# A change to a kernel

A Trainium2 kernel in raw Bass. Each change is traced through the code before it is run; then its result is given, and at the end why.

## The inputs

From the reference program:

~~~python
D_MODEL = 1024
BATCH = 1
SEQ = 256
DEPTH = 2
HEAD_DIM = 64
BRANCH_DIM = 512
CONV_CH = BRANCH_DIM
CONV_K = 3
ATT_HEADS = BRANCH_DIM // HEAD_DIM
ATT_DIM = ATT_HEADS * HEAD_DIM
RWKV_HEADS = BRANCH_DIM // HEAD_DIM
RWKV_DIM = RWKV_HEADS * HEAD_DIM
DECAY_LORA = 64
AAA_LORA = 64
GATE_LORA = 128
N_BRANCH = 3
MIX_DIM = CONV_CH + ATT_DIM + RWKV_DIM
MOBA_BLOCK = 256
MOBA_TOPK = 3
MOBA_Q_CHUNK = 32
ROPE_THETA = 10000.0
D_FF = 2816
N_EXPERTS = 8
EXPERT_TOPK = 2
MOE_ROWS = 256
LN_EPS = 1e-5
GN_EPS = 64e-5
DN_ALPHA = (2 * DEPTH) ** 0.25
DN_BETA = (8 * DEPTH) ** -0.25
N_DENSE = (DEPTH + 1) // 2
N_MOE = DEPTH // 2
IN_SPLITS = [CONV_CH] * 3 + [ATT_DIM] * 3 + [RWKV_DIM] * 3 + [DECAY_LORA, AAA_LORA, GATE_LORA] + [D_MODEL] * N_BRANCH
P_TOTAL = sum(IN_SPLITS)
SHIFT_DIM = 3 * RWKV_DIM + DECAY_LORA + AAA_LORA + GATE_LORA
kernel_name = "hybrid_conv_moba_rwkv7_deepnorm_moe"
_drawn_inputs = setup_inputs
def setup_inputs(seed: int = 0) -> dict:
    key = jax.random.key(seed)
    ks = jax.random.split(key, 32)
    n = lambda i, shape, s: jax.random.normal(ks[i], shape, jnp.float32) * s
    L = DEPTH
    return {
        "x": n(0, (BATCH, SEQ, D_MODEL), 1.0),
        "w_in": n(1, (L, D_MODEL, P_TOTAL), D_MODEL ** -0.5),
        "conv_w": n(2, (L, CONV_K, CONV_CH), CONV_K ** -0.5),
        "shift_mu": jax.random.uniform(ks[3], (L, SHIFT_DIM), jnp.float32),
        "decay_w0": jax.random.uniform(ks[4], (L, RWKV_DIM), jnp.float32, -4.0, 0.5),
        "decay_w2": n(5, (L, DECAY_LORA, RWKV_DIM), 0.1 * DECAY_LORA ** -0.5),
        "aaa_a0": n(6, (L, RWKV_DIM), 0.1),
        "aaa_w2": n(7, (L, AAA_LORA, RWKV_DIM), AAA_LORA ** -0.5),
        "gate_w2": n(8, (L, GATE_LORA, RWKV_DIM), GATE_LORA ** -0.5),
        "k_k": 1.0 + n(9, (L, RWKV_DIM), 0.1),
        "k_a": 1.0 + n(10, (L, RWKV_DIM), 0.1),
        "r_k": n(11, (L, RWKV_HEADS, HEAD_DIM), 0.1),
        "gn_g": 1.0 + n(12, (L, RWKV_DIM), 0.1),
        "gn_b": n(13, (L, RWKV_DIM), 0.02),
        "w_branch": n(14, (L, MIX_DIM, D_MODEL), BRANCH_DIM ** -0.5),
        "w_out": n(15, (L, D_MODEL, D_MODEL), D_MODEL ** -0.5 * DN_BETA),
        "ln1_g": 1.0 + n(16, (L, D_MODEL), 0.1),
        "ln1_b": n(17, (L, D_MODEL), 0.02),
        "ln2_g": 1.0 + n(18, (L, D_MODEL), 0.1),
        "ln2_b": n(19, (L, D_MODEL), 0.02),
        "ffn_w_gate": n(20, (N_DENSE, D_MODEL, D_FF), D_MODEL ** -0.5),
        "ffn_w_up": n(21, (N_DENSE, D_MODEL, D_FF), D_MODEL ** -0.5),
        "ffn_w_down": n(22, (N_DENSE, D_FF, D_MODEL), D_FF ** -0.5 * DN_BETA),
        "router_w": n(23, (N_MOE, D_MODEL, N_EXPERTS), D_MODEL ** -0.5),
        "moe_w_gate": n(24, (N_MOE, N_EXPERTS, D_MODEL, D_FF), D_MODEL ** -0.5),
        "moe_w_up": n(25, (N_MOE, N_EXPERTS, D_MODEL, D_FF), D_MODEL ** -0.5),
        "moe_w_down": n(26, (N_MOE, N_EXPERTS, D_FF, D_MODEL), D_FF ** -0.5 * DN_BETA),
    }
def setup_inputs(seed=0):
    import zlib
    import numpy as np
    out = dict(_drawn_inputs(seed))
    spreads = {}
    factors = {'decay_w2': 8.0, 'aaa_a0': 5.771, 'k_k': 8.0, 'k_a': 2.775, 'gn_g': 3.312, 'gn_b': 8.0}
    for name, (base, spread) in spreads.items():
        noise = np.random.default_rng([zlib.crc32(name.encode()), seed]).standard_normal(out[name].shape)
        drawn = base * np.exp(spread * noise) if base else spread * noise
        out[name] = __import__('jax').numpy.asarray(drawn.astype(out[name].dtype))
    for name, factor in factors.items():
        out[name] = (out[name] * factor).astype(out[name].dtype)
    return out
~~~

## The kernel

This version passes the check below. Parts that the changes do not touch are left out, as marked.

~~~python
import math
from contextlib import ExitStack
import numpy as np
import concourse.bass as bass
from concourse import mybir
F32 = mybir.dt.float32
F32R = mybir.dt.float32r
I32 = mybir.dt.int32
U32 = mybir.dt.uint32
ALU = mybir.AluOpType
ACT = mybir.ActivationFunctionType
AX = mybir.AxisListType
P = 128
# ... lines 14 to 16 left out
NT = T // P
L = 2
HD = 64
# ... lines 20 to 29 left out
LEVELS = 7
C_ID, C_BLK, C_ROT, C_SI, C_LEV = 0, P, 2 * P, 3 * P, 5 * P
C_COS = C_LEV + LEVELS * P
C_SIN = C_COS + T
C_END = C_SIN + T
# ... lines 35 to 42 left out
SEGMENTS = (("lora", 4608, 1, 1), ("rkv", 3072, 6, 6), ("conv", 0, 6, 6), ("gate0", 4864, 4, 4), ("branch0", 0, 2, 4),
            ("qkv", 1536, 6, 6), ("gate1", 6912, 4, 4), ("branch1", 2, 2, 4),
            ("gate2", 5888, 4, 4), ("branch2", 1, 2, 4), ("out", 0, 4, 0))
UNIT0 = {s[0]: sum(x[2] for x in SEGMENTS[:i]) for i, s in enumerate(SEGMENTS)}
JOB0 = {s[0]: sum(x[3] for x in SEGMENTS[:i]) for i, s in enumerate(SEGMENTS)}
MIX_UNITS = sum(s[2] for s in SEGMENTS)
MIX_JOBS = sum(s[3] for s in SEGMENTS)
# ... lines 50 to 59 left out
LAST = ((2, 0), (0, 0), (1, 0), (1, 1), (2, 0))
# ... lines 61 to 66 left out
    earlier = [y for y in range(x) if place_of(y) == place_of(x)]
# ... lines 68 to 70 left out
def layer_unit(l):
    return l * (MIX_UNITS + FFN_UNITS)
TIMELINE = (
    ("units", "lora", 0, 1), ("units", "rkv", 0, 1),
    ("shift", 6), ("lora_in",),
    ("units", "rkv", 1, 2), ("shift", 0), ("lora_w", 0), ("rate_w", 0),
    ("units", "rkv", 2, 3), ("decay", 0), ("shift", 1), ("lora_a", 0), ("rate_a", 0),
    ("spill",), ("units", "rkv", 3, 4), ("shift", 2), ("ksq", 0), ("exps", 0), ("ss", 0), ("knorm", 0),
    ("units", "rkv", 4, 5), ("shift", 3), ("kk", 0),
    ("units", "rkv", 5, 6), ("shift", 4), ("prep", 0),
# ... lines 81 to 104 stand in the diff
)
def trunk(nc, x, x_t, w_in, w_branch, w_out, w2, gate_w2, par, const, const_att, const_moe, ln_gb,
          router, ffn_gate, ffn_up, ffn_down, moe_gate, moe_up, moe_down, out):
    ctx = ExitStack()
    with ctx:
        place = {"at": -(-nc.sbuf_base // 64) * 64}
        def sb_at(name, shape, offset, dt=F32):
            return nc.alloc_sbuf_tensor_at(name, shape, dt, offset=offset)
        def sb(name, shape, dt=F32):
            t = sb_at(name, shape, place["at"], dt)
            place["at"] += -(-4 * math.prod(shape[1:]) // 32) * 32
            return t
# ... lines 117 to 123 left out
        xtok_at = place["at"]
        merged = sb("merged", [P, KD, T])
        xtok = sb_at("xtok", [P, NT, D], xtok_at)
        cst = sb("cst", [P, C_END])
        prm = sb("prm", [P, L, NPAR])
# ... lines 129 to 134 stand in the diff
        sgate = sb("sgate", [P, KD, T])
        t1, t2, t3, t4, t6, td = (sb(f"t_{n}", [P, 2, T]) for n in ("a", "r", "k", "g", "b", "d"))
# ... lines 137 to 145 stand in the diff
        s_s = sb("s_s", [P, 2, P])
        assert place["at"] <= nc.sbuf_usable_end, (place["at"], nc.sbuf_usable_end)
        end_of_sbuf = place["at"]
        dsh = sb_at("dsh", [P, 14, T], sc_at + 4 * 2 * D)
        place["at"] = sc_at
# ... lines 151 to 175 left out
        W = [nc.alloc_psum_tensor(f"W{i}", [P, 512], F32) for i in range(3)]
        Y = [nc.alloc_psum_tensor(f"Y{i}", [P, 512], F32) for i in range(4)]
        E = nc.alloc_psum_tensor("E", [P, 512], F32)
        spill = nc.dram_tensor("x_spill", (T, D), F32, kind="Internal").ap()
        ident = cst[:, C_ID:C_ID + P]
        blk = cst[:, C_BLK:C_BLK + P]
        rot = cst[:, C_ROT:C_ROT + P]
# ... lines 183 to 191 stand in the diff
            return prm[:, l, PAR[name] + i:PAR[name] + i + 1]
        S = {}
        def sem(name):
            if name not in S:
                S[name] = ctx.enter_context(nc.semaphore(name))
            return S[name]
# ... lines 198 to 205 left out
        w_used = sem("w_used")
        def wait_jobs(eng, jobs):
            for b in range(3):
                eng.wait_ge(bank_free[b], (jobs - b + 2) // 3)
        def chained(eng, name):
            s, n = sem(name), [0]
            def link(ins):
                n[0] += 1
                ins.then_inc(s, 1)
                eng.wait_ge(s, n[0])
# ... lines 216 to 218 left out
        def _(sp):
# ... lines 220 to 250 left out
            for l in range(L):
                for kind, where, n, _ in SEGMENTS:
# ... lines 253 to 263 left out
                    else:
                        for q in range(n):
                            load_cols(u + q, 0, w_in[l], where + 256 * q)
                            if u + q == 1:
                                sp.dma_start(prm[:], par).then_inc(sem("prm_full"), 16)
                                sp.dma_start(cst[:], const).then_inc(sem("cst_full"), 16)
# ... lines 270 to 274 left out
            def expert_loads(u, cold):
                def load_tile(x, e, c, src, k):
                    pl = place_of(x)
                    back, y = tile_before(x)
# ... lines 279 to 323 left out
        def _(pe):
# ... lines 325 to 328 left out
            def unit_ready(u, i=0):
                pe.wait_ge(lo_done, u + 1 + 3 * i)
            def job_bank(j, i=0):
                if j >= 3:
                    pe.wait_ge(bank_free[j % 3], j // 3 + i)
                return tiles(W[j % 3][:])
# ... lines 335 to 353 stand in the diff
                pe.wait_ge(sem("o_lo_ready"), 3 * l + b + 1)
                wh, wl = (w[u % 3][:].rearrange("p (k c) -> p k c", k=BT) for w in (w_hi, w_lo))
                for h in range(2):
                    bank = job_bank(j + h)
                    for m in range(2):
                        c = slice((2 * h + m) * P, (2 * h + m + 1) * P)
                        for k in range(BT):
                            last = mm3(bank[:, m, :], (wh[:, k, c], wl[:, k, c]), (o_hi[:, k, :], o_lo[:, k, :]),
                                       k == 0, k == BT - 1)
                    last.then_inc(w_used if h else sem("half_done"), 1)
            def out_unit(l, q, u):
# ... lines 365 to 367 left out
                for t in range(NT):
                    tk = slice(t * P, (t + 1) * P)
                    for k in range(2):
                        kk = 2 * q + k
# ... lines 372 to 378 left out
            def units(l, kind, a, b):
                u0, j0 = layer_unit(l) + UNIT0[kind], l * MIX_JOBS + JOB0[kind]
                if kind == "out":
                    for q in range(a, b):
                        out_unit(l, q, u0 + q).then_inc(w_used, 1)
# ... lines 384 to 389 left out
            def transpose(out_ap, in_ap):
                return nc.tensor.transpose(out_ap, in_ap, ident)
# ... lines 392 to 396 left out
            def lora_w(l, p):
                n = 2 * l + p
                if n == 0:
                    pe.wait_ge(sem("cst_full"), 16)
# ... lines 401 to 406 left out
            def lora_a(l, p):
                pe.wait_ge(sem("rate_w_ready"), 2 * l + p + 1)
                lora_map(l, p, 1)
            def ss(l, p):
# ... lines 411 to 414 left out
            def tok(l, p):
# ... lines 416 to 430 left out
            def scores(l, p):
                n = 2 * l + p
                pe.wait_ge(sem("decayed_ready"), n + 1)
                pe.wait_ge(sem("tok_ready"), n + 1)
                pe.wait_ge(sem("bonus_ready"), n + 1)
                for u in range(8):
                    c, h = divmod(u, 4)
                    bank = Y[(1 + u) % 4]
                    if u >= 4:
                        pe.wait_ge(sem("score_ready"), 8 * n + u - 3)
                    rhs = ar[:, h, c].rearrange("p s t -> p (s t)")
# ... lines 442 to 478 stand in the diff
                    last = nc.tensor.matmul(Y[0][:, hc], sc[:, 4 * c + h, 2, :], vtok[:, c, hc], start=True, stop=c == 0)
                    if c:
                        last = nc.tensor.matmul(Y[0][:, hc], ar[:, h, 1, 0, :], s_s[:, m, half], start=False, stop=True)
# ... lines 482 to 488 stand in the diff
                    for m in range(2):
                        mc = slice(m * P, (m + 1) * P)
                        nc.tensor.matmul(Y[3][:, mc], bktok[:, 0, mc], u_s[:, 2 * m:2 * m + 2, :].rearrange("p a b -> p (a b)"),
                                         start=True, stop=False)
                        last = nc.tensor.matmul(Y[3][:, mc], bktok[:, 1, mc], vtok[:, 0, mc], start=False, stop=True)
# ... lines 494 to 504 left out
            def finish(l, p):
# ... lines 506 to 517 left out
            def rope(l, s):
                wait_jobs(pe, l * MIX_JOBS + JOB0["qkv"] + s + 1)
# ... lines 520 to 523 left out
            def heads(l):
# ... lines 525 to 529 left out
            def att_scores(l):
                pe.wait_ge(sem("qp_zero"), l + 1)
                pe.wait_ge(sem("qp_ready"), l + 1)
                for h in range(8):
                    bank = tiles(Y[(2 + h) % 4][:], 4)
# ... lines 535 to 541 left out
            def probs_t(l):
# ... lines 543 to 549 left out
            def att_out(l):
                for h in range(8):
                    pe.wait_ge(sem("pt_ready"), 8 * l + h + 1)
                    o = tiles((E if h < 4 else Y[3])[:])[(h % 2) * HD:(h % 2 + 1) * HD, (h // 2) % 2, :]
                    hc = slice(h * HD, (h + 1) * HD)
# ... lines 555 to 565 left out
            def gate_up(u, i, f, nt, fresh=None):
# ... lines 567 to 570 left out
                bank = tiles(W[odd][:])
# ... lines 572 to 579 left out
                last.then_inc(w_used, 1)
# ... lines 581 to 586 left out
            def down(u, i, g, nt, first, final):
# ... lines 588 to 599 left out
                last.then_inc(w_used, 1)
# ... lines 601 to 615 left out
            def select_rows(half):
                for k in range(4):
                    kk = slice((4 * half + k) * P, (4 * half + k + 1) * P)
# ... lines 619 to 622 left out
            def experts(u, q):
# ... lines 624 to 626 left out
                def project(bank, x, e, ks, n, c=0):
# ... lines 628 to 631 left out
                    last.then_inc(w_used, 1)
# ... lines 633 to 656 left out
                def down_half(x, e, m, half, first=False, final=False, c=0):
# ... lines 658 to 665 left out
                    last.then_inc(w_used, 1)
# ... lines 667 to 714 left out
                head(0, CHUNKS * q)
                with pe.Fori(0, NE - 1) as e:
# ... lines 717 to 723 stand in the diff
                    if name in handlers:
                        handlers[name](l, *args)
# ... lines 726 to 753 left out
        def _(act):
            link = chained(act, "act_chain")
            A = nc.scalar.activation
            def split_hi(u, i=0):
                act.wait_ge(raw_full[u % 3], UD * (u // 3 + 1 + i))
                if u >= 3:
                    act.wait_ge(w_used, u - 2 + 3 * i)
                A(w_hi[u % 3][:], raw[u % 3][:], ACT.Copy).then_inc(hi_done, 1)
            def split_expert(u, x, e, n, c=0):
                act.wait_ge(landed[place_of(x)], full_at(x, n) + 16 * c)
                act.wait_ge(w_used, u + FFN_UNITS * e + x - 2 + 6 * c)
                A(w_hi[(u + x) % 3][:], landing(place_of(x))[:], ACT.Copy).then_inc(hi_done, 1)
            def out_of_bank(kind, q, u, j):
                act.wait_ge(w_used, u + 1)
                dst = {"lora": rkvl[:, 12:14, :], "rkv": rkvl[:, 2 * q:2 * q + 2, :], "conv": share[:, 2 * q:2 * q + 2, :],
                       "qkv": share[:, 2 * q:2 * q + 2, :]}.get(kind, sgate[:, (2 * q) % KD:(2 * q) % KD + 2, :])
                A(dst, tiles(W[j % 3][:]), ACT.Sigmoid if kind.startswith("gate") else ACT.Copy)\
# ... lines 771 to 780 stand in the diff
                        if u0 + q + 2 >= MOE_U0:
                            split_expert(MOE_U0, u0 + q + 2 - MOE_U0, 0, 0)
                        else:
                            split_hi(u0 + q + 2)
                    return
                for q in range(a, b):
# ... lines 787 to 792 stand in the diff
                    act.dma_start(spill.rearrange("(n p) d -> p n d", p=P), xtok[:]).then_inc(sem("spilled"), 16)
            def lora_in(l):
                act.wait_ge(sem("lora_shifted"), l + 1)
                link(A(rkvl[0:64, 12, :], rkvl[0:64, 12, :], ACT.Tanh))
                A(rkvl[:, 13, :], rkvl[:, 13, :], ACT.Sigmoid).then_inc(sem("lora_in_ready"), 1)
            def rate_w(l, p):
# ... lines 799 to 807 left out
            def rate_a(l, p):
# ... lines 809 to 812 left out
            def exps(l, p):
# ... lines 814 to 816 left out
                A(t3[:], t2[:], ACT.Exp, scale=KAPPA).then_inc(sem("act_t3"), 1)
                act.wait_ge(sem("act_t3"), n + 1)
                A(t2[:], t2[:], ACT.Exp, scale=-KAPPA)
                A(state_decay[p], state_decay[p], ACT.Exp, scale=-KAPPA).then_inc(sem("exp_ready"), 1)
            def knorm(l, p):
                act.wait_ge(sem("ss_done"), 2 * l + p + 1)
                A(td[:].rearrange("p m t -> p (m t)"), E[:], ACT.Sqrt).then_inc(sem("knorm_ready"), 1)
            def tok(l, p):
# ... lines 825 to 845 stand in the diff
                A(fin2.rearrange("p m t -> p (m t)"), Y[1][:], ACT.Sqrt, bias=small[:, 8:9], scale=1.0 / HD)\
                    .then_inc(sem("gn_sd_ready"), 1)
            def heads(l):
# ... lines 849 to 854 left out
                for h in range(2):
                    rows = slice(h * HD, (h + 1) * HD)
# ... lines 857 to 862 left out
            def softmax(l, half):
# ... lines 864 to 870 left out
            def probs_t(l):
                for h in range(8):
                    act.wait_ge(sem("pt_done"), 8 * l + h + 1)
                    A(pr[:, h, :, :].rearrange("p s q -> p (s q)"), Y[h % 3][:, 0:3 * P], ACT.Copy).then_inc(sem("pt_ready"), 1)
            def att_out(l):
                act.wait_ge(w_used, layer_unit(l) + UNIT0["branch1"] + 2)
                act.wait_ge(sem("att_done"), 2 * l + 1)
                A(o_hi[:, 0:2, :], tiles(E[:]), ACT.Copy).then_inc(sem("o_half_ready"), 1)
                act.wait_ge(sem("att_done"), 2 * l + 2)
                A(o_hi[:, 2:4, :], tiles(Y[3][:]), ACT.Copy).then_inc(sem("o_hi_ready"), 1)
                act.wait_ge(sem("o_lo_ready"), 3 * l + 3)
                act.dma_start(gb[:], ln_gb[2 * l]).then_inc(sem("gb_full"), 16)
            def osplit(l, b):
# ... lines 884 to 888 left out
                act.wait_ge(w_used, layer_unit(l) + (UNIT0["branch0"] + 2 if b else 0))
                A(o_hi[:], src[:, 0:BT, :], ACT.Copy).then_inc(sem("o_hi_ready"), 1)
            def msplit(l, half):
                for q in (2 * half, 2 * half + 1):
                    act.wait_ge(sem("gated"), 8 * l + 4 + q + 1)
                    c = slice(2 * q, 2 * q + 2)
                    A(x_hi[:, c, :], merged[:, c, :], ACT.Copy).then_inc(sem("mhi_ready"), 1)
# ... lines 896 to 910 left out
            def ln_split(m):
                for k in range(4):
                    act.wait_ge(sem("xf_ready"), 4 * m + k + 1)
                    A(x_hi[:, 2 * k:2 * k + 2, :], xf[:, 2 * k:2 * k + 2, :], ACT.Copy).then_inc(sem("x_hi_ready"), 1)
            def silu(f, nt, used):
                odd, f = f
                act.wait_ge(w_used, used)
                if not isinstance(f, int) or f >= 2:
                    act.wait_ge(sem("hid_ready"), f - 1)
                A(sil[:, odd, 0:nt, :], tiles(W[odd][:])[:, 0:nt, 0:P], ACT.Silu).then_inc(sem("silu_ready"), 1)
            def hid_hi(g, nt, used):
                act.wait_ge(sem("ht_done"), g + 1)
                act.wait_ge(w_used, used)
                A(o_hi[:, 0:2, 0:nt * P], tiles(W[2][:])[:, :, 0:nt * P], ACT.Copy).then_inc(sem("hhi_ready"), 1)
# ... lines 925 to 949 left out
            def experts(u, q, cold):
                def used(x, e, c=0):
                    return u + FFN_UNITS * e + x + 1 + 6 * c
                def sil_of(x, e, m, c=0, n=512):
                    act.wait_ge(w_used, used(x, e, c))
                    if not isinstance(m, int) or m >= 1:
                        act.wait_ge(sem("hid_made"), m)
                    A(sil[:].rearrange("p a t c -> p (a t c)")[:, 0:n], W[0][:, 0:n], ACT.Silu).then_inc(sem("sil_made"), 1)
                def turned_hi(m, n=4, free=None):
                    act.wait_ge(sem("turned"), m + 1)
                    if free is not None:
                        act.wait_ge(w_used, free)
                    A(o_hi[:, 0:n, 0:P], tiles(W[2][:], 4)[:, 0:n, :], ACT.Copy).then_inc(sem("turned_hi"), 1)
                def chunk(e, n, m, x, c=0, first=False):
                    split_expert(u, x + 2, e, n, c)
                    split_expert(u, x + 3, e, n, c)
                    if first:
                        act.wait_ge(sem("selt_done"), n + 1)
                        A(selt[:], E[:, 0:T], ACT.Copy).then_inc(sem("selt_ready"), 1)
# ... lines 969 to 973 left out
                def expert(e, follow):
# ... lines 975 to 984 left out
                    if follow:
                        act.wait_ge(w_used, used(TAIL + 1, e))
# ... lines 987 to 992 left out
                    act.wait_ge(w_used, used(TAIL + 4, e))
# ... lines 994 to 1013 left out
            for k in range(4):
                c = slice(2 * k, 2 * k + 2)
                act.wait_ge(sem(f"x_full{k}"), 16)
                A(x_hi[:, c, :], xf[:, c, :], ACT.Copy).then_inc(sem("x_hi_ready"), 1)
            act.dma_start(w2_s[:], w2[0]).then_inc(sem("w2_full"), 16)
            act.dma_start(gw2_s[:], gate_w2[0]).then_inc(sem("gw2_full"), 16)
# ... lines 1020 to 1027 stand in the diff
                    if name in handlers:
                        handlers[name](l, *args)
                ln_scale(2 * l)
                if l == 0:
                    split_hi(MIX_UNITS + 2)
# ... lines 1033 to 1042 left out
            A(facc[0:NE, 0, 0:T], Y[0][0:NE, 0:T], ACT.Copy).then_inc(sem("router_ready"), 1)
            act.wait_ge(sem("top_ready"), 1)
            A(route[:, :, R_EXP:R_EXP + 1], route[:, :, R_EXP:R_EXP + 1], ACT.Exp).then_inc(sem("gexp_ready"), 1)
# ... lines 1046 to 1053 left out
        def _(pool):
            link = chained(pool, "pool_chain")
            def scale_xtok(m, t):
# ... lines 1057 to 1059 left out
                last = nc.gpsimd.tensor_tensor(xtok[:, t, :], xtok[:, t, :], gb[:, 1, :], ALU.add)
# ... lines 1061 to 1064 left out
            nc.gpsimd.memset(small[:], 0.0).then_inc(sem("pool_zero"), 1)
            pool.wait_ge(sem("pool_zero"), 1)
# ... lines 1067 to 1072 stand in the diff
        @block.vector
        def _(dve):
            link = chained(dve, "dve_chain")
            V = nc.vector
            def mark(ins, name, value):
                ins.then_inc(sem(name), 1)
                dve.wait_ge(sem(name), value)
            def split_lo(u, i=0):
                dve.wait_ge(hi_done, u + 1 + 3 * i)
                V.tensor_tensor(w_lo[u % 3][:], raw[u % 3][:], w_hi[u % 3][:].bitcast(F32), ALU.subtract)\
                    .then_inc(lo_done, 1)
# ... lines 1084 to 1087 left out
            def units(l, kind, a, b):
                u0, j0 = layer_unit(l) + UNIT0[kind], l * MIX_JOBS + JOB0[kind]
                for q in range(a, b):
                    if u0 + q + 2 >= MOE_U0:
                        split_expert(MOE_U0, u0 + q + 2 - MOE_U0, 0)
                    else:
# ... lines 1094 to 1099 stand in the diff
                    if b == 0 and l:
                        dve.wait_ge(sem("spilled"), 16)
                for h in range(2):
                    if h == 0:
                        dve.wait_ge(sem("half_done"), 2 * (3 * l + b) + q + 1)
                    else:
                        dve.wait_ge(w_used, u + 1)
# ... lines 1107 to 1109 left out
                    V.tensor_tensor(dst, tiles(W[(j + h) % 3][:]), sgate[:, ft, :], ALU.mult).then_inc(free, 1)
# ... lines 1111 to 1114 left out
            def shift(l, q):
                wait_jobs(dve, l * MIX_JOBS + (JOB0["lora"] if q == 6 else JOB0["rkv"] + q) + 1)
# ... lines 1117 to 1126 left out
            def conv(l, half):
                if half == 0:
                    wait_jobs(dve, l * MIX_JOBS + JOB0["gate0"])
# ... lines 1130 to 1141 left out
            def decay(l, p):
# ... lines 1143 to 1151 left out
                half = small[:, 0:4]
# ... lines 1153 to 1155 left out
            def ksq(l, p):
# ... lines 1157 to 1160 left out
            def kk(l, p):
# ... lines 1162 to 1165 left out
            def prep(l, p):
# ... lines 1167 to 1183 left out
            def decayed(l, p):
                n = 2 * l + p
                if n == 0:
                    dve.wait_ge(sem("ar_zero"), 1)
                arv = ar[:].rearrange("p (m h) c s t -> p m h c s t", h=2)
                for s, src in ((0, t1), (1, t2)):
                    for h in range(2):
                        rows = slice(h * HD, (h + 1) * HD)
                        last = V.tensor_copy(arv[rows, :, h, :, s, :], src[rows].rearrange("p m (c t) -> p m c t", c=NT))
                mark(last, "decayed_ready", n + 1)
            def bonus(l, p):
                n = 2 * l + p
# ... lines 1196 to 1203 stand in the diff
                    dve.wait_ge(sem("xtok_ready"), 2)
                si = cst[:, C_SI:C_SI + 2 * P].unsqueeze(1).to_broadcast([P, 2, 2 * P])
                for u in range(8):
# ... lines 1207 to 1230 stand in the diff
                mark(V.tensor_copy(g_s[:].rearrange("p a b -> p (a b)"), Y[0][:, 0:256]), "g_ready", 2 * n + c + 1)
                dve.wait_ge(sem("u_done"), 2 * n + c + 1)
                mark(V.tensor_copy(u_s[:].rearrange("p a b -> p (a b)"), Y[1][:, 0:256]), "u_ready", 2 * n + c + 1)
                if c == 0:
                    dve.wait_ge(sem("s_done"), n + 1)
                    mark(V.tensor_tensor(s_s[:], tiles(Y[3][:, 0:256]), state_decay[p].unsqueeze(2).to_broadcast([P, 2, P]),
                                         ALU.mult), "s_ready", n + 1)
            def finish(l, p):
# ... lines 1239 to 1255 left out
            def rope(l, s):
# ... lines 1257 to 1262 left out
            def heads(l):
# ... lines 1264 to 1267 left out
            def att_scores(l):
# ... lines 1269 to 1278 left out
            def softmax(l, half):
                dve.wait_ge(sem("e_ready"), 2 * l + half + 1)
# ... lines 1281 to 1286 left out
            def att_out(l):
# ... lines 1288 to 1292 left out
            def osplit(l, b):
# ... lines 1294 to 1302 left out
            def layer_norm(m, src, added=None, used=0):
                def moments(t, h):
                    if added and h == 0:
                        if t == 0:
                            dve.wait_ge(sem("sum_done"), m + 1)
                        else:
                            dve.wait_ge(w_used, used)
# ... lines 1310 to 1421 left out
            def experts(u, q, part, cold):
# ... lines 1423 to 1429 left out
                def hid_of(x, e, m, c=0, n=512):
                    dve.wait_ge(sem("sil_made"), m + 1)
                    dve.wait_ge(w_used, used(x, e, c))
# ... lines 1433 to 1435 left out
                    V.tensor_tensor(h, s, W[1][:, 0:n], ALU.mult).then_inc(sem("hid_made"), 1)
# ... lines 1437 to 1503 left out
            for k in range(4):
                dve.wait_ge(sem("x_hi_ready"), k + 1)
                c = slice(2 * k, 2 * k + 2)
                V.tensor_tensor(x_lo[:, c, :], xf[:, c, :], x_hi[:, c, :].bitcast(F32), ALU.subtract)\
                    .then_inc(sem("x_lo_ready"), 1)
            split_lo(0)
# ... lines 1510 to 1517 stand in the diff
                    if name in handlers:
                        handlers[name](l, *args)
                dve.wait_ge(sem("xres_full"), 16 * (l + 1))
                layer_norm(2 * l, xtok, lambda t, h: Y[2 * t + h][:], layer_unit(l) + MIX_UNITS)
# ... lines 1522 to 1536 left out
def constants():
# ... lines 1538 to 1541 left out
    half = HD // 2
# ... lines 1543 to 1550 left out
def kernel(**inputs):
# ... lines 1552 to 1556 left out
    conv = a["conv_w"]
# ... lines 1558 to 1566 left out
    data = {
        "x": x, "x_t": x.T.reshape(KD, P, T).transpose(1, 0, 2), "w_in": a["w_in"], "w_branch": a["w_branch"],
        "w_out": a["w_out"], "w2": w2, "gate_w2": a["gate_w2"], "par": par, "const": general, "const_att": att,
        "const_moe": moe, "ln_gb": ln_gb, "router": a["router_w"][0].reshape(KD, P, NE).transpose(1, 0, 2),
        "ffn_gate": a["ffn_w_gate"][0], "ffn_up": a["ffn_w_up"][0], "ffn_down": a["ffn_w_down"][0],
        "moe_gate": a["moe_w_gate"].reshape(NE * D, DFF), "moe_up": a["moe_w_up"].reshape(NE * D, DFF),
# ... lines 1573 to 1581 left out
~~~

## The check

Each version is built for the chip and then run in the instruction-level simulator with its race detector on. The run must end, and the outputs must be finite and agree with the reference within bounds. A version can fail by a data race, a semaphore race, a deadlock, NaN or inf, wrong values, a read of memory that it has not written, or a refusal by the build. The simulator fills memory that was never written with NaN and refuses most reads of bytes that still belong to an earlier tile.

## Change 1, to the kernel above

~~~diff
--- before.py
+++ after.py
@@ -81,24 +81,26 @@
     ("units", "conv", 0, 1), ("decayed", 0), ("shift", 5), ("tok", 0), ("bonus", 0),
     ("units", "conv", 1, 2), ("scores", 0),
     ("units", "conv", 2, 3), ("invert", 0),
-    ("lora_w", 1), ("rate_w", 1), ("units", "conv", 3, 4), ("level", 0, 1),
-    ("decay", 1), ("lora_a", 1), ("rate_a", 1), ("units", "conv", 4, 5), ("level", 0, 2),
-    ("ksq", 1), ("exps", 1), ("units", "conv", 5, 6), ("level", 0, 3),
-    ("ss", 1), ("knorm", 1), ("units", "gate0", 0, 1), ("kk", 1), ("level", 0, 4),
-    ("units", "gate0", 1, 2), ("prep", 1), ("level", 0, 5),
-    ("conv", 0), ("units", "gate0", 2, 3), ("level", 0, 6),
+    ("lora_w", 1), ("rate_w", 1), ("front", "conv", 3), ("mx", 0, 1), ("back", "conv", 3), ("dx", 0, 1),
+    ("decay", 1), ("lora_a", 1), ("rate_a", 1), ("front", "conv", 4), ("mx", 0, 2), ("back", "conv", 4), ("dx", 0, 2),
+    ("ksq", 1), ("exps", 1), ("front", "conv", 5), ("mx", 0, 3), ("back", "conv", 5), ("dx", 0, 3),
+    ("ss", 1), ("knorm", 1), ("front", "gate0", 0), ("kk", 1), ("mx", 0, 4), ("back", "gate0", 0), ("dx", 0, 4),
+    ("front", "gate0", 1), ("prep", 1), ("mx", 0, 5), ("back", "gate0", 1), ("dx", 0, 5),
+    ("conv", 0), ("front", "gate0", 2), ("mx", 0, 6), ("back", "gate0", 2), ("dx", 0, 6),
     ("chain", 0, 0), ("units", "gate0", 3, 4), ("conv", 1), ("chain", 0, 1), ("osplit", 0),
     ("units", "branch0", 0, 1), ("finish", 0),
     ("units", "branch0", 1, 2), ("decayed", 1),
     ("units", "qkv", 0, 1), ("tok", 1), ("bonus", 1),
     ("units", "qkv", 1, 2), ("scores", 1),
-    ("units", "qkv", 2, 3), ("invert", 1), ("rope", 0), ("level", 1, 1),
-    ("units", "qkv", 3, 4), ("rope", 1), ("level", 1, 2),
-    ("units", "qkv", 4, 5), ("rope", 2), ("level", 1, 3),
-    ("units", "qkv", 5, 6), ("rope", 3), ("level", 1, 4),
-    ("units", "gate1", 0, 1), ("level", 1, 5), ("level", 1, 6),
-    ("units", "gate1", 1, 2), ("chain", 1, 0), ("chain", 1, 1), ("finish", 1),
-    ("units", "gate1", 2, 4), ("osplit", 1), ("heads",), ("units", "branch1", 0, 2),
+    ("units", "qkv", 2, 3), ("invert", 1), ("rope", 0),
+    ("front", "qkv", 3), ("mx", 1, 1), ("back", "qkv", 3), ("dx", 1, 1), ("rope", 1),
+    ("front", "qkv", 4), ("mx", 1, 2), ("back", "qkv", 4), ("dx", 1, 2), ("rope", 2),
+    ("front", "qkv", 5), ("mx", 1, 3), ("back", "qkv", 5), ("dx", 1, 3), ("rope", 3),
+    ("front", "gate1", 0), ("mx", 1, 4), ("back", "gate1", 0), ("dx", 1, 4),
+    ("front", "gate1", 1), ("mx", 1, 5), ("back", "gate1", 1), ("dx", 1, 5),
+    ("front", "gate1", 2), ("mx", 1, 6), ("back", "gate1", 2), ("dx", 1, 6),
+    ("chain", 1, 0), ("chain", 1, 1), ("finish", 1),
+    ("units", "gate1", 3, 4), ("osplit", 1), ("heads",), ("units", "branch1", 0, 2),
     ("att_scores",), ("units", "gate2", 0, 1), ("softmax", 0), ("units", "gate2", 1, 2), ("softmax", 1),
     ("units", "gate2", 2, 4), ("probs_t",), ("att_out",), ("units", "branch2", 0, 1), ("msplit", 0), ("units", "branch2", 1, 2),
     ("msplit", 1), ("units", "out", 0, 4),
@@ -129,6 +131,7 @@
         small = sb("small", [P, 128])
         w2_s = sb("w2_s", [P, 2, BR])
         gw2_s = sb("gw2_s", [P, BR])
+        cm = sb("cm", [P, LEVELS, HD])
         arena = place["at"]
         rkvl = sb("rkvl", [P, 14, T])
         share = sb("share", [P, 12, T])
@@ -137,9 +140,8 @@
         ar = sb("ar", [P, 4, 2, 2, P])
         sc_at = place["at"]
         sc = sb("sc", [P, 8, 4, P])
-        xm = sb("xm", [P, 8, P])
-        xt = sb("xt", [P, 8, P])
-        mt = sb("mt", [P, 8, P])
+        xt = sb("xt", [P, 8, 2, HD])
+        xn, mc, ac = (sb(name, [P, 8, HD]) for name in ("xn", "mc", "ac"))
         vtok = sb("vtok", [P, NT, 2 * P])
         bktok = sb("bktok", [P, 2, 2 * P])
         g_s = u_s = sb("gu_s", [P, 4, HD])
@@ -183,9 +185,11 @@
         strict = cst[:, C_SI:C_SI + P]
         def tiles(ap, n=2):
             return ap.rearrange("p (m t) -> p m t", m=n)
-        def level_mask(v):
-            return cst[:, C_LEV + v * P:C_LEV + (v + 1) * P].unsqueeze(1).to_broadcast([P, 4, P])
-        fin1, fin2 = (xm[:, 4 * i:4 * i + 4, :].rearrange("p (m c) t -> p m (c t)", c=2) for i in range(2))
+        HALVES = (slice(0, HD), slice(HD, P))
+        TOP = LEVELS - 1
+        def each_of_8(column):
+            return cm[:, column, :].unsqueeze(1).to_broadcast([P, 8, HD])
+        fin1, fin2 = (a[:].rearrange("p (m c) t -> p m (c t)", c=4) for a in (mc, xn))
         state_decay = [small[:, 4 + 6 * p:6 + 6 * p] for p in range(2)]
         NB = (W[0], W[1], W[2], E)
         def par_col(l, name, i):
@@ -335,19 +339,25 @@
             def x_part(m, k):
                 if k % 2 == 0:
                     pe.wait_ge(sem("x_lo_ready"), 4 * m + k // 2 + 1)
-            def proj_unit(u, j, fresh=None):
-                i = 0
-                unit_ready(u, i)
-                bank = job_bank(j, i)
+            def proj_unit(u, j, fresh=None, parts=(0, 1)):
+                if 0 in parts:
+                    unit_ready(u)
+                    job_bank(j)
+                bank = tiles(W[j % 3][:])
                 wh, wl = (w[u % 3][:].rearrange("p (k c) -> p k c", k=KD) for w in (w_hi, w_lo))
-                for m in range(2):
+                for m in parts:
                     c = slice(m * P, (m + 1) * P)
                     for k in range(KD):
                         if fresh is not None and m == 0:
                             x_part(fresh, k)
                         last = mm3(bank[:, m, :], (wh[:, k, c], wl[:, k, c]), (x_hi[:, k, :], x_lo[:, k, :]),
                                    k == 0, k == KD - 1)
-                last.then_inc(w_used, 1)
+                if 1 in parts:
+                    last.then_inc(w_used, 1)
+            def front(l, kind, q):
+                proj_unit(layer_unit(l) + UNIT0[kind] + q, l * MIX_JOBS + JOB0[kind] + q, parts=(0,))
+            def back(l, kind, q):
+                proj_unit(layer_unit(l) + UNIT0[kind] + q, l * MIX_JOBS + JOB0[kind] + q, parts=(1,))
             def branch_unit(l, b, u, j):
                 unit_ready(u)
                 pe.wait_ge(sem("o_hi_ready"), 3 * l + b + 1)
@@ -442,37 +452,49 @@
                     nc.tensor.matmul(bank[:, 0:256], t6[:, h // 2, c * P:(c + 1) * P], rhs, start=True, stop=True)
                     nc.tensor.matmul(bank[:, 256:512], t3[:, h // 2, c * P:(c + 1) * P], rhs, start=True, stop=True)\
                         .then_inc(sem("score_done"), 1)
+            def blocks(bank, left, right):
+                for u in range(8):
+                    for half in HALVES:
+                        last = nc.tensor.matmul(tiles(bank[:], 8)[half, u, :], left(half, u), right(half, u), start=True, stop=True)
+                return last
             def invert(l, p):
-                untranspose(2 * l + p, 0)
-            def untranspose(n, v):
-                for c in range(NT):
-                    pe.wait_ge(sem("xt_ready"), 2 * LEVELS * n + 2 * v + c + 1)
-                    for h in range(4):
-                        last = transpose(tiles(Y[c][:], 4)[:, h, :], xt[:, 4 * c + h, :])
-                    last.then_inc(sem("x_done"), 1)
-            def level(l, p, v):
-                n = 2 * l + p
-                at = 2 * (LEVELS - 1) * n + 2 * (v - 1)
-                for c in range(NT):
-                    pe.wait_ge(sem("x_ready"), at + c + 1)
-                    pe.wait_ge(sem("mt_ready"), at + c + 1)
-                    for h in range(4):
-                        last = nc.tensor.matmul(tiles(Y[c][:], 4)[:, h, :], mt[:, 4 * c + h, :], xm[:, 4 * c + h, :],
+                n = 2 * l + p
+                if n == 0:
+                    pe.wait_ge(sem("compact_ready"), 1)
+                pe.wait_ge(sem("xt0_ready"), n + 1)
+                blocks(Y[0], lambda half, u: xt[half, u, 0, :], lambda half, u: cm[half, TOP, :])\
+                    .then_inc(sem("x0_done"), 1)
+            def mx(l, p, v):
+                n = 2 * l + p
+                if v == 1:
+                    pe.wait_ge(sem("x0_ready"), n + 1)
+                else:
+                    pe.wait_ge(sem("x_ready"), 5 * n + v - 1)
+                if v < TOP:
+                    pe.wait_ge(sem("mc_ready"), 5 * n + v)
+                    last = blocks(Y[0], lambda half, u: mc[half, u, :], lambda half, u: xn[half, u, :])
+                else:
+                    for u in range(8):
+                        last = nc.tensor.matmul(tiles(Y[0][:], 8)[HD:P, u, :], sc[0:HD, u, 0, HD:P], xn[0:HD, u, :],
                                                 start=True, stop=True)
-                    last.then_inc(sem("mx_done"), 1)
-                for c in range(NT):
-                    pe.wait_ge(sem("mx_ready"), at + c + 1)
-                    for h in range(4):
-                        last = nc.tensor.matmul(tiles(Y[2 + c][:], 4)[:, h, :], mt[:, 4 * c + h, :], xt[:, 4 * c + h, :],
+                last.then_inc(sem("mx_done"), 1)
+            def dx(l, p, v):
+                n = 2 * l + p
+                pe.wait_ge(sem("mx_ready"), TOP * n + v)
+                if v < TOP:
+                    blocks(Y[1], lambda half, u: mc[half, u, :], lambda half, u: xt[half, u, 0, :])
+                    last = blocks(Y[2], lambda half, u: xt[half, u, 0, :], lambda half, u: mc[half, u, :])
+                else:
+                    for u in range(8):
+                        last = nc.tensor.matmul(tiles(Y[1][:], 8)[0:HD, u, :], mc[HD:P, u, :], xt[HD:P, u, 0, :],
                                                 start=True, stop=True)
-                    last.then_inc(sem("dxt_done"), 1)
-                if v < LEVELS - 1:
-                    untranspose(n, v)
+                last.then_inc(sem("dx_done"), 1)
             def chain(l, p, c):
                 n = 2 * l + p
                 heads = [(h, h // 2, slice(h * HD, (h + 1) * HD), slice((h % 2) * HD, (h % 2 + 1) * HD)) for h in range(4)]
                 if c == 0:
-                    pe.wait_ge(sem("xt_ready"), 2 * LEVELS * (n + 1))
+                    pe.wait_ge(sem("corner_ready"), n + 1)
+                    pe.wait_ge(sem("column_ready"), n + 1)
                 else:
                     pe.wait_ge(sem("s_ready"), n + 1)
                 for h, m, hc, half in heads:
@@ -482,7 +504,8 @@
                 last.then_inc(sem("g_done"), 1)
                 pe.wait_ge(sem("g_ready"), 2 * n + c + 1)
                 for h, m, hc, half in heads:
-                    last = nc.tensor.matmul(Y[1][:, hc], xt[:, 4 * c + h, :], g_s[:, h, :], start=True, stop=True)
+                    nc.tensor.matmul(Y[1][0:HD, hc], xt[0:HD, 4 * c + h, 0, :], g_s[0:HD, h, :], start=True, stop=True)
+                    last = nc.tensor.matmul(Y[1][HD:P, hc], xt[:, 4 * c + h, 1, :], g_s[:, h, :], start=True, stop=True)
                 last.then_inc(sem("u_done"), 1)
                 pe.wait_ge(sem("u_ready"), 2 * n + c + 1)
                 if c == 0:
@@ -717,7 +740,7 @@
                     expert(e, True)
                 expert(NE - 1, False)
             handlers = {"units": units, "lora_w": lora_w, "lora_a": lora_a, "ss": ss, "tok": tok, "scores": scores, "invert": invert,
-                        "level": level, "chain": chain, "finish": finish, "rope": rope, "heads": heads, "att_scores": att_scores,
+                        "front": front, "back": back, "mx": mx, "dx": dx, "chain": chain, "finish": finish, "rope": rope, "heads": heads, "att_scores": att_scores,
                         "probs_t": probs_t, "att_out": att_out}
             for l in range(L):
                 for name, *args in TIMELINE:
@@ -771,10 +794,10 @@
                     .then_inc(bank_free[j % 3], 1)
             def units(l, kind, a, b):
                 u0, j0 = layer_unit(l) + UNIT0[kind], l * MIX_JOBS + JOB0[kind]
-                if kind == "qkv":
+                if kind == "qkv" and a == 0:
                     act.wait_ge(sem("o_hi_ready"), 3 * l + 1)
                     act.wait_ge(sem("o_lo_ready"), 3 * l + 1)
-                if kind in ("gate1", "gate2"):
+                if kind in ("gate1", "gate2") and a == 0:
                     wait_jobs(act, l * MIX_JOBS + JOB0[f"branch{int(kind[-1]) - 1}"] + 4)
                 if kind == "out" or kind.startswith("branch"):
                     for q in range(a, b):
@@ -787,6 +810,12 @@
                     if kind != "lora" or l == 0:
                         split_hi(u0 + q + 2)
                     out_of_bank(kind, q, u0 + q, j0 + q)
+            def front(l, kind, q):
+                if kind == "gate1" and q == 0:
+                    wait_jobs(act, l * MIX_JOBS + JOB0["branch0"] + 4)
+                split_hi(layer_unit(l) + UNIT0[kind] + q + 2)
+            def back(l, kind, q):
+                out_of_bank(kind, q, layer_unit(l) + UNIT0[kind] + q, l * MIX_JOBS + JOB0[kind] + q)
             def spill_stream(l):
                 if l:
                     act.wait_ge(sem("xtok_ready"), 2)
@@ -825,21 +854,24 @@
                 act.wait_ge(sem("tok_done"), 2 * l + p + 1)
                 A(vtok[:].rearrange("p c v -> p (c v)"), E[:], ACT.Copy)
                 A(bktok[:].rearrange("p c v -> p (c v)"), Y[0][:], ACT.Copy).then_inc(sem("tok_ready"), 1)
-            def copy_x(n, v):
-                at = 2 * (LEVELS - 1) * n + 2 * v
-                for c in range(NT):
-                    act.wait_ge(sem("x_done"), at + c + 1)
-                    A(xm[:, 4 * c:4 * c + 4, :], tiles(Y[c][:], 4), ACT.Copy).then_inc(sem("x_ready"), 1)
+            def scores(l, p):
+                n = 2 * l + p
+                act.wait_ge(sem("score_ready"), 8 * n + 8)
+                for half in HALVES:
+                    last = A(ac[half], sc[half, :, 0, half], ACT.Copy)
+                last.then_inc(sem("ac_ready"), 1)
             def invert(l, p):
-                copy_x(2 * l + p, 0)
-            def level(l, p, v):
-                n = 2 * l + p
-                at = 2 * (LEVELS - 1) * n + 2 * (v - 1)
-                for c in range(NT):
-                    act.wait_ge(sem("mx_done"), at + c + 1)
-                    A(mt[:, 4 * c:4 * c + 4, :], tiles(Y[c][:], 4), ACT.Copy).then_inc(sem("mx_ready"), 1)
-                if v < LEVELS - 1:
-                    copy_x(n, v)
+                n = 2 * l + p
+                act.wait_ge(sem("x0_done"), n + 1)
+                A(xn[:], tiles(Y[0][:], 8), ACT.Copy).then_inc(sem("x0_ready"), 1)
+            def mx(l, p, v):
+                n = 2 * l + p
+                if v == TOP:
+                    act.wait_ge(sem("x_ready"), 5 * n + 5)
+                    A(xt[HD:P, :, 1, :], xt[HD:P, :, 0, :], ACT.Copy).then_inc(sem("column_ready"), 1)
+                act.wait_ge(sem("mx_done"), TOP * n + v)
+                rows = slice(HD if v == TOP else 0, P)
+                A(mc[rows], tiles(Y[0][:], 8)[rows], ACT.Copy).then_inc(sem("mx_ready"), 1)
             def finish(l, p):
                 n = 2 * l + p
                 act.wait_ge(sem("var_done"), n + 1)
@@ -1020,8 +1052,8 @@
             split_hi(0)
             split_hi(1)
             handlers = {"units": units, "lora_in": lora_in, "rate_w": rate_w, "rate_a": rate_a, "exps": exps,
-                        "knorm": knorm, "tok": tok, "invert": invert, "level": level, "finish": finish,
-                        "heads": heads, "softmax": softmax, "probs_t": probs_t, "att_out": att_out,
+                        "knorm": knorm, "tok": tok, "scores": scores, "invert": invert, "mx": mx, "finish": finish,
+                        "front": front, "back": back, "heads": heads, "softmax": softmax, "probs_t": probs_t, "att_out": att_out,
                         "osplit": osplit, "msplit": msplit, "spill": spill_stream}
             for l in range(L):
                 for name, *args in TIMELINE:
@@ -1067,6 +1099,17 @@
             link(nc.gpsimd.memset(small[:, 8:9], GN_EPS))
             nc.gpsimd.memset(small[:, 9:10], LN_EPS).then_inc(sem("eps_ready"), 1)
             nc.gpsimd.memset(ar[:], 0.0).then_inc(sem("ar_zero"), 1)
+            pool.wait_ge(sem("cst_full"), 16)
+            pool.wait_ge(sem("ar_zero"), 1)
+            for half in HALVES:
+                link(nc.gpsimd.tensor_copy(cm[half, 0:TOP, :], cst[half, C_LEV:C_LEV + TOP * P]
+                                           .rearrange("p (v c) -> p v c", c=P)[:, :, half]))
+                last = nc.gpsimd.tensor_copy(cm[half, TOP, :], cst[half, C_ID:C_ID + P][:, half])
+                if half.start:
+                    last.then_inc(sem("compact_ready"), 1)
+                else:
+                    link(last)
+            pool.wait_ge(sem("compact_ready"), 1)
             for m in range(3):
                 for t in range(NT):
                     scale_xtok(m, t)
@@ -1094,6 +1137,8 @@
                         split_lo(u0 + q + 2)
                     if kind.startswith("branch"):
                         gate_unit(l, int(kind[-1]), q, u0 + q, j0 + 2 * q)
+            def front(l, kind, q):
+                split_lo(layer_unit(l) + UNIT0[kind] + q + 2)
             def gate_unit(l, b, q, u, j):
                 if q == 0:
                     wait_jobs(dve, l * MIX_JOBS + JOB0[f"branch{b}"])
@@ -1196,8 +1241,6 @@
                 dve.wait_ge(sem("bonus_done"), n + 1)
                 mark(V.tensor_tensor(rkvl[:, 2 * p:2 * p + 2, :], tiles(Y[3][:]), rkvl[:, 8 + 2 * p:10 + 2 * p, :], ALU.mult),
                      "bonus_ready", n + 1)
-            def mask_level(n, v, c):
-                return V.tensor_tensor(mt[:, 4 * c:4 * c + 4, :], sc[:, 4 * c:4 * c + 4, 0, :], level_mask(v), ALU.mult)
             def scores(l, p):
                 n = 2 * l + p
                 if n == 2:
@@ -1207,24 +1250,26 @@
                     dve.wait_ge(sem("score_done"), 8 * n + u + 1)
                     mark(V.tensor_tensor(sc[:, u].rearrange("p (b s) t -> p b (s t)", b=2), tiles(Y[(1 + u) % 4][:]), si, ALU.mult),
                          "score_ready", 8 * n + u + 1)
+            def mask_level(n, v):
+                mark(V.tensor_tensor(mc[:], ac[:], each_of_8(v), ALU.mult), "mc_ready", 5 * n + v)
             def invert(l, p):
                 n = 2 * l + p
-                for c in range(NT):
-                    link(mask_level(n, 0, c))
-                    mark(V.tensor_tensor(xt[:, 4 * c:4 * c + 4, :], mt[:, 4 * c:4 * c + 4, :],
-                                         ident.unsqueeze(1).to_broadcast([P, 4, P]), ALU.add),
-                         "xt_ready", 2 * LEVELS * n + c + 1)
-                for c in range(NT):
-                    mark(mask_level(n, 1, c), "mt_ready", 2 * (LEVELS - 1) * n + c + 1)
-            def level(l, p, v):
-                n = 2 * l + p
-                for c in range(NT):
-                    dve.wait_ge(sem("dxt_done"), 2 * (LEVELS - 1) * n + 2 * (v - 1) + c + 1)
-                    mark(V.tensor_tensor(xt[:, 4 * c:4 * c + 4, :], xt[:, 4 * c:4 * c + 4, :], tiles(Y[2 + c][:], 4), ALU.add),
-                         "xt_ready", 2 * LEVELS * n + 2 * v + c + 1)
-                if v < LEVELS - 1:
-                    for c in range(NT):
-                        mark(mask_level(n, v + 1, c), "mt_ready", 2 * (LEVELS - 1) * n + 2 * v + c + 1)
+                if n == 0:
+                    dve.wait_ge(sem("compact_ready"), 1)
+                dve.wait_ge(sem("ac_ready"), n + 1)
+                link(V.tensor_tensor(mc[:], ac[:], each_of_8(0), ALU.mult))
+                mark(V.tensor_tensor(xt[:, :, 0, :], mc[:], each_of_8(TOP), ALU.add), "xt0_ready", n + 1)
+                mask_level(n, 1)
+            def dx(l, p, v):
+                n = 2 * l + p
+                dve.wait_ge(sem("dx_done"), TOP * n + v)
+                if v == TOP:
+                    mark(V.tensor_copy(xt[0:HD, :, 1, :], tiles(Y[1][:], 8)[0:HD]), "corner_ready", n + 1)
+                    return
+                V.tensor_tensor(xt[:, :, 0, :], xt[:, :, 0, :], tiles(Y[1][:], 8), ALU.add)
+                mark(V.tensor_tensor(xn[:], xn[:], tiles(Y[2][:], 8), ALU.add), "x_ready", 5 * n + v)
+                if v < TOP - 1:
+                    mask_level(n, v + 1)
             def chain(l, p, c):
                 n = 2 * l + p
                 dve.wait_ge(sem("g_done"), 2 * n + c + 1)
@@ -1510,8 +1555,8 @@
             split_lo(1)
             dve.wait_ge(sem("prm_full"), 16)
             handlers = {"units": units, "shift": shift, "conv": conv, "decay": decay, "ksq": ksq, "kk": kk, "prep": prep,
-                        "decayed": decayed, "bonus": bonus, "scores": scores, "invert": invert, "level": level, "chain": chain,
-                        "finish": finish, "rope": rope, "heads": heads, "att_scores": att_scores, "softmax": softmax,
+                        "decayed": decayed, "bonus": bonus, "scores": scores, "invert": invert, "dx": dx, "chain": chain,
+                        "front": front, "finish": finish, "rope": rope, "heads": heads, "att_scores": att_scores, "softmax": softmax,
                         "att_out": att_out, "osplit": osplit, "msplit": msplit}
             for l in range(L):
                 for name, *args in TIMELINE:
~~~

### Trace

1. The hunks, in order.
 - TIMELINE: `level` becomes `mx` and `dx`; some `units` become `front` and `back`; gate1 unit 2 moves ahead of chain 1.
 - SBUF: adds `cm` [P,7,64]; drops `xm`, `xt`, `mt` (each [P,8,128]); adds `xt` [P,8,2,64] and `xn`, `mc`, `ac` [P,8,64].
 - `fin1`, `fin2` move onto `mc`, `xn`.
 - PE: `proj_unit` takes parts; new `front`, `back`, `blocks`, `invert`, `mx`, `dx`; chain's waits and its Y[1] product change.
 - ACT: unit waits gain `a == 0`; new `front`, `back`, `scores`, `invert`, `mx`.
 - Pool: builds `cm`.
 - DVE: `front`, `mask_level`, `invert`, `dx`.

2. Space. Removed: 3 × 4096 = 12288 B per partition. Added: 4096 + 3 × 2048 + 7·64·4 = 1792, giving 12032. The total falls by 256 B. `dsh` at `sc_at + 8192` spans 14·256·4 = 14336 B if T = 256 (NT = 2 follows from 8 = 4·NT), ending 22528 past `sc_at`. sc takes 16384, xt 4096, xn 2048, which totals 22528 exactly. It formerly overlapped sc and part of xm and xt; now sc, xt and xn. `place["at"] = sc_at` starts aliases whose lines are left out; later phases overlay the arena. `cm` sits before `arena`, so those overlays do not reach it.

3. Does `dsh` (shift) race with xt or xn? dsh serves the shift steps, the last being `shift 5`, before `scores`. In layer 1, shift follows layer 0's end. The shift and `dx` writers are both on DVE, but ACT writes xn in `invert`, after `x0_done`, after `xt0_ready`, which follows all DVE shifts. ACT's `scores` writes `ac`, past dsh, after score_ready. This closes within a layer.

4. `cm` construction. Pool waits `cst_full` 16 and `ar_zero`. Per half: copy of columns 0..5, linked; then column TOP from ident. First half: `half.start` is 0, so `link(last)`; second: `half.start` is 64, so `compact_ready` increments. For half 1 the first copy is linked before the last, so `compact_ready` = 1 covers all four. Slices: `cst[half, C_LEV:C_LEV+768]` rearranged to [64,6,128], then `[:, :, half]` is [64,6,64], matching. `cst[half, C_ID..][:, half]` is the diagonal identity block. Is C_LEV resident to the end? cst is not overwritten in the printed lines. The masks are block diagonal inside each 64 half for v = 0..5; level 6 joins the halves. The Pool's start-partition 64 is legal.

5. Does Pool's wait hold anything back? Its later work, `scale_xtok`, belongs to layer norm; `cst_full` comes from sp early. No cycle appears.

6. Invert start. ACT `scores` waits `score_ready` 8n+8, copies `sc[half,:,0,half]` into `ac` in two pieces and increments on the second. The skill page calls ScalarE's queue strict FIFO with increments on completion; the two run in order, so the second's completion follows the first's. WAR on `ac` in n+1: DVE's last read of `ac` is `mask_level(n,5)`, marked before later score_ready marks. Closed. DVE then links mc = ac·cm[0], xt[:,:,0,:] = mc + cm[TOP], `xt0_ready`. `mask_level(n,1)` then overwrites mc after xt0's mark: DVE waited. `mc_ready` = 5n+1.

7. PE `invert`: blocks with left = xt[half], right = identity [64,64]. out = xtᵀ·I, giving X from Xᵀ. Output rows `half`, bank Y[0] viewed [128,8,64] = 512 columns. K = 64, M = 64, partitions matching: row tile and column tile agree. But two halves write one bank: tiles (0,0) and (64,64) are different row tiles and different column tiles. The skill page says different row tiles may not access the same PSUM bank at once, with the measured collision being bank × quadrant; the halves use quadrants 0–1 and 2–3, which measured clean for different engines and for row tiles is stated in the same bank × quadrant. Does start=True in half 1 clear half 0's bits? Each clears whole bank × its quadrants; each u is a single matmul, so nothing accumulates. Closed.
 Was Y[0] free? The previous use, scores' Y[0] at u = 3 and 7, was read by DVE before score_ready 8n+8; xt0_ready follows that through ac_ready. Closed.

8. mx, v = 1: waits `x0_ready` n+1 and `mc_ready` 5n+1. Product mcᵀ·xn: Y[0], whose previous reader (ACT's xn copy) is covered by x0_ready. `mx_done` 6n+v. ACT then writes mc from Y[0], `mx_ready` 6n+v. mc's other readers: the PE's mx matmuls, ordered by mx_done. Good: DVE wrote mc, marked.
 dx: waits mx_ready; Y[1] = mcᵀ·xt where mc = M X with mc-level = A-transposed: (MX)ᵀXᵀ-form = XᵀMᵀ...; with xt = Xᵀ, lhsT = mc = MX, result (MX)ᵀXᵀ = (XMX)ᵀ. Correct for xt. Y[2] = xtᵀ·mc = X·MX. Correct for xn. Does mc as lhsT give M·X? out = mcᵀ·xn, and sc plane 0 holds the transposed matrix, as the old code's `mt` did. Good.

9. DVE dx: waits dx_done 6n+v; xt add, then xn add with mark. The first has no mark; the second's completion covers it on a FIFO engine, and the two touch disjoint data. `x_ready` 5n+v for v = 1..5. Then mask_level(n,v+1) for v<5 writes mc: prior readers (PE dx) are covered by dx_done, value 5n+v+1. For v = 5 none. Next mx v waits x_ready 5n+v−1 and mc_ready 5n+v: v = 5 needs 5n+4 and 5n+5. Matches. Y[1], Y[2] rewriting at dx v+1 is behind mx_ready after x_ready. Closed. For v = 6: x_ready 5n+5, the top.

10. Top. mx 6: lhsT sc[0:64,u,0,64:128], rhs xn[0:64], output rows 64..127: row tile 0, column tile 64. K = 64, legal. ACT copies mc[64:128] from Y[0][64:128]; earlier reads of mc were done (dx_done 5 through x_ready). dx 6: lhsT mc[64:128], rhs xt[64:128,u,0], output Y[1][0:64]. DVE copies to xt[0:64,:,1,:] from Y[1][0:64]. Transposed corner: X = [[A,0],[C,B]], C = B·M21·A; xt corner upper right = Cᵀ = (M21A)ᵀ Bᵀ. mc = M21·A = (M21ᵀ)ᵀA with sc upper right = M21ᵀ. Correct. The sign is shared with the other levels: formerly mask v times sc; are the level masks 0/1 or signed? cm copies levels 0..5 but level 6 uses raw `sc`, with no mask. `constants` is left out. With `si` holding the strict and inclusive masks, sc's sign is from the matmul operands; the old level mask could carry a sign only in those lines. `xt0 = ac·lev0 + I` with add suggests masks only. The lines are left out, so no finding rests there.

11. ACT's column copy: xt[64:128,:,1,:] ← xt[64:128,:,0,:] after x_ready 5n+5. So chain's lhsT `xt[:,4c+h,1,:]` is [Cᵀ;Bᵀ], K = 128, M = 64, output rows 64..127; rows 0..63 from xt[0:64,·,0]. u = X g is right. chain waits corner_ready and column_ready, once at c = 0; both chunks are covered. WAR in the next n: DVE dx top writes for n+1 after PE chain n in queue order through dx_done. ACT's column write follows x_ready of n+1, likewise.

12. Chain c = 0 writes Y[0]: last reader ACT mc copy at v = 6, covered since PE waited mx_ready 6n+6. Y[1] has its DVE reader before corner_ready. In finish, fin1 = mc, fin2 = xn, [P,8,64] rearranged with c=4 to [P,2,256]: matches. finish follows chain, whose u_done and later semaphores imply PE's dx is past. But chain's writers of mc after finish n: n+1 invert: DVE `link` writes mc while finish readers of fin1 may be PE matmuls or ACT; ACT writes fin2. PE's finish reads precede invert(n+1) by many handshakes: finish 0, then scores 1, then ac_ready from ACT in order, and PE scores' completion follows finish's matmuls. Closed.

13. Units split. PE front waits unit and bank, back only does part 1 and increments. Between them mx uses Y[0]; W banks are untouched. `rope` uses banks left out, but previously ran in the same place, between qkv units and level; now after `dx` 1. Does rope use Y[0..2] or xt? Rope 0 stands after invert 1 and before mx 1, as before level 1; its lines are left out. Rope 1 formerly ran before level 2, now after dx 1, the same point in PE order.

14. Cross-engine order for deadlock. ACT front does split_hi(u+2), waiting `w_used` u (unit u−1 done). ACT mx then copies mx_done, then back waits w_used u+1: PE issues back after mx. PE dx needs mx_ready, issued by ACT before its back. No cycle. DVE front split_lo(u+2) waits hi_done. DVE's dx comes after. DVE `conv 0` precedes front gate0 2; needs jobs up to gate0 start, complete.
 ACT `gate1` at units 3,4 skips the wait; front q = 0 holds it. qkv units 1.. skip waits already met by q = 0. gate2 (0,1) keeps; fine.

15. Weight: the bank accumulates parts separately: part 0 with start clears the bank, part 1's start clears bits again while part 0 is finished. The same flags as before. Between, ACT does not read W until w_used.

16. Weighing. The riskiest new access is the shared `mc` buffer, written by DVE and ACT, closed by mx_ready, dx_done and mc_ready in turn. Remaining doubt rests on left-out lines (level mask signs, rope and finish banks). A pass is forecast.

Verdict before the run: it passes the check (chance of passing: 80 in 100).

### Result

The version passed the check. It also gave the right result on a Trainium2 chip.

## Why change 1 passed

A near version failed with a data race:

~~~text
RaceCondition: Serialization hazard (Pool instruction with Q7 core 4 writing SBUF partitions 64-79 then Pool instruction with Q7 core 0 writing SBUF partitions 64-79): the earlier instruction is Pool instruction #8 and engine Pool is only synchronized with Pool instructions through #6 when the current instruction issues; two Q7 cores both reading, or both writing, the same 16 SBUF partitions at the same time can corrupt data and hang the Pool engine (seen on trn2 hardware). Make the Pool engine wait for the earlier instruction's completion before it issues the current one.
Earlier instruction:
[cut]
~~~

From that version to this one (the hunks that bear on the fault; 6 others are left out):

~~~diff
--- before.py
+++ after.py
@@ -1101,9 +1101,14 @@
             nc.gpsimd.memset(ar[:], 0.0).then_inc(sem("ar_zero"), 1)
             pool.wait_ge(sem("cst_full"), 16)
+            pool.wait_ge(sem("ar_zero"), 1)
             for half in HALVES:
-                nc.gpsimd.tensor_copy(cm[half, 0:LAST, :], cst[half, C_LEV:C_LEV + LAST * P]
-                                      .rearrange("p (v c) -> p v c", c=P)[:, :, half])
-                last = nc.gpsimd.tensor_copy(cm[half, LAST, :], cst[half, C_ID:C_ID + P][:, half])
-            last.then_inc(sem("compact_ready"), 1)
+                link(nc.gpsimd.tensor_copy(cm[half, 0:TOP, :], cst[half, C_LEV:C_LEV + TOP * P]
+                                           .rearrange("p (v c) -> p v c", c=P)[:, :, half]))
+                last = nc.gpsimd.tensor_copy(cm[half, TOP, :], cst[half, C_ID:C_ID + P][:, half])
+                if half.start:
+                    last.then_inc(sem("compact_ready"), 1)
+                else:
+                    link(last)
+            pool.wait_ge(sem("compact_ready"), 1)
             for m in range(3):
                 for t in range(NT):
~~~

The easiest break was on Pool, where `cm` is filled by copies that start at partition 64.

The message's core numbers count from the operand's start partition. A full-height instruction uses core 4 for partitions 64-79, while `cm[half, ...]` with the second half uses core 0 there. The GPSIMD page says consecutive Pool instructions are no barrier between cores. The message adds that two cores writing the same 16 partitions can corrupt data and hang Pool; the tensors need not overlap.

The near version issued the copies after `cst_full` alone. Its message pairs core 4 with core 0 on 64-79, with Pool synchronized only through #6 and the earlier instruction being #8. The text of that earlier instruction is cut, but only a full-height instruction puts core 4 on 64-79, and the second one after the last linked memset, `small[:, 8:9]`, is `nc.gpsimd.memset(ar[:], 0.0)`, whose completion nothing on Pool awaited.

Here `pool.wait_ge(sem("ar_zero"), 1)` holds the copies until that memset completes. `link` completes the first three copies. `half.start` is 0 and then 64, so the fourth alone raises `compact_ready`. The added `pool.wait_ge(sem("compact_ready"), 1)` keeps later Pool work, such as `scale_xtok`, from starting over that copy. The need for this last wait is not run separately.

The trace in hindsight. The outcome was reached without the deciding risk. Steps 4 and 5 traced `compact_ready` and looked for a cycle, but did not ask which core serves partitions 64-79; step 16 ranked `mc` as riskiest.

Step 2, "part of xm and xt", is false: `dsh` ran from 8192 to 22528, covering all of the old `xm` (16384 to 20480) and half of `xt`.

Step 7 gives the guide's rule, which names the whole bank, and then closes on the measured collision, which was per bank and quadrant; no printed line makes the second half's matmul in `blocks` wait for the first's, and the run reported no fault there.

Steps 10, 12 and 13 rest partly on left-out lines (`constants`, `finish`, `rope`). The result settles the mask-sign doubt for these inputs.

To carry over. When Pool gains instructions that start at a nonzero partition, count each Q7 core from the operand's start and check for a completion wait against full-height Pool work before and after, even on different tensors.
